# Odd-layer value projections, the second-half modulation and the early output projection moved to earlier head iterations

A Trainium2 kernel in raw Bass, reviewed for correctness before it was run.

## The reference

~~~python
import math
import jax, jax.numpy as jnp
from jax import lax
import numpy as np
D_MODEL = 1024
BATCH = 1
SEQ = 256
DEPTH = 2
CHUNK = 64
Q_BLOCK = 128
EPS = 1e-6
SB_HEAD_DIM = 64
SB_WIDTH = D_MODEL // 2
SB_HEADS = SB_WIDTH // SB_HEAD_DIM
CONV_WIDTH = D_MODEL // 2
CONV_KERNEL = 31
EVEN_IN = 3 * SB_WIDTH + 2 * CONV_WIDTH
EVEN_MIX = SB_WIDTH + CONV_WIDTH
DIFF_HEAD_DIM = 64
DIFF_HEADS = D_MODEL // (2 * DIFF_HEAD_DIM)
DIFF_V_DIM = 2 * DIFF_HEAD_DIM
DIFF_QK_WIDTH = DIFF_HEADS * 2 * DIFF_HEAD_DIM
ODD_IN = 2 * DIFF_QK_WIDTH + DIFF_HEADS * DIFF_V_DIM
ODD_MIX = DIFF_HEADS * DIFF_V_DIM
ALIBI_MAX_EXP = 8.0
N_GROUPS = 4
EXPERTS_PER_GROUP = 8
N_EXPERTS = N_GROUPS * EXPERTS_PER_GROUP
TOP_K = 2
D_EXPERT = D_MODEL // 2
MOE_BLOCK = 256
N_EVEN = (DEPTH + 1) // 2
N_ODD = DEPTH // 2
kernel_name = "hybrid_stickbreak_conformer_diffattn_hmoe"
def rmsnorm(x, g):
    x32 = x.astype(jnp.float32)
    y = x32 * lax.rsqrt(jnp.mean(x32 * x32, axis=-1, keepdims=True) + EPS)
    return (y * g.astype(jnp.float32)).astype(x.dtype)
def stick_breaking_attention(q, k, v):
    B, H, S, d = q.shape
    nb = S // Q_BLOCK
    scale = d ** -0.5
    qb = q.reshape(B, H, nb, Q_BLOCK, d).transpose(2, 0, 1, 3, 4)
    key_pos = jnp.arange(S)
    def block(args):
        q_blk, i = args
        z = jnp.einsum('bhqd,bhkd->bhqk', q_blk, k).astype(jnp.float32) * scale
        t = i * Q_BLOCK + jnp.arange(Q_BLOCK)
        causal = key_pos[None, :] < t[:, None]
        log_fail = jnp.where(causal, jax.nn.log_sigmoid(-z), 0.0)
        tail = lax.cumsum(log_fail, axis=3, reverse=True) - log_fail
        a = jnp.where(causal, jnp.exp(jax.nn.log_sigmoid(z) + tail), 0.0)
        return jnp.einsum('bhqk,bhkd->bhqd', a.astype(v.dtype), v)
    out = lax.map(block, (qb, jnp.arange(nb)))
    return out.transpose(1, 2, 0, 3, 4).reshape(B, H, S, d)
def conformer_conv(u, b_glu, dw, dw_b, ln_g, ln_b):
    u = u + b_glu
    a, g = jnp.split(u, 2, axis=-1)
    h = a * jax.nn.sigmoid(g)
    h = lax.conv_general_dilated(h, dw[:, None, :], window_strides=(1,),
                                 padding=[(CONV_KERNEL - 1, 0)],
                                 dimension_numbers=('NWC', 'WIO', 'NWC'),
                                 feature_group_count=CONV_WIDTH) + dw_b
    h32 = h.astype(jnp.float32)
    mu = jnp.mean(h32, axis=-1, keepdims=True)
    var = jnp.mean(jnp.square(h32 - mu), axis=-1, keepdims=True)
    h = ((h32 - mu) * lax.rsqrt(var + EPS) * ln_g.astype(jnp.float32) + ln_b.astype(jnp.float32)).astype(u.dtype)
    return jax.nn.silu(h)
def diff_attention(q1, q2, k1, k2, v, lam, slopes):
    B, H, S, d = q1.shape
    nb = S // Q_BLOCK
    scale = d ** -0.5
    key_pos = jnp.arange(S)
    def to_blocks(t):
        return t.reshape(B, H, nb, Q_BLOCK, d).transpose(2, 0, 1, 3, 4)
    def block(args):
        qa, qb, i = args
        t = i * Q_BLOCK + jnp.arange(Q_BLOCK)
        allowed = (key_pos[None, :] // CHUNK) <= (t[:, None] // CHUNK)
        dist = jnp.abs(t[:, None] - key_pos[None, :]).astype(jnp.float32)
        bias = jnp.where(allowed[None], -slopes[:, None, None] * dist[None], -jnp.inf)
        s1 = jnp.einsum('bhqd,bhkd->bhqk', qa, k1).astype(jnp.float32) * scale + bias
        s2 = jnp.einsum('bhqd,bhkd->bhqk', qb, k2).astype(jnp.float32) * scale + bias
        p = jax.nn.softmax(s1, axis=-1) - lam * jax.nn.softmax(s2, axis=-1)
        return jnp.einsum('bhqk,bhkd->bhqd', p.astype(v.dtype), v)
    out = lax.map(block, (to_blocks(q1), to_blocks(q2), jnp.arange(nb)))
    return out.transpose(1, 2, 0, 3, 4).reshape(B, H, S, DIFF_V_DIM)
def even_mixer(h, w_in, b_glu, dw, dw_b, ln_g, ln_b, w_out):
    B, S, _ = h.shape
    proj = h @ w_in
    def heads(t):
        return t.reshape(B, S, SB_HEADS, SB_HEAD_DIM).transpose(0, 2, 1, 3)
    q = heads(proj[..., :SB_WIDTH])
    k = heads(proj[..., SB_WIDTH:2 * SB_WIDTH])
    v = heads(proj[..., 2 * SB_WIDTH:3 * SB_WIDTH])
    a_out = stick_breaking_attention(q, k, v).transpose(0, 2, 1, 3).reshape(B, S, SB_WIDTH)
    b_out = conformer_conv(proj[..., 3 * SB_WIDTH:], b_glu, dw, dw_b, ln_g, ln_b)
    return jnp.concatenate([a_out, b_out], axis=-1) @ w_out
def odd_mixer(h, w_in, q_g, k_g, lq1, lk1, lq2, lk2, sub_g, w_out, lam_init, slopes):
    B, S, _ = h.shape
    proj = h @ w_in
    q = proj[..., :DIFF_QK_WIDTH].reshape(B, S, DIFF_HEADS, 2, DIFF_HEAD_DIM)
    k = proj[..., DIFF_QK_WIDTH:2 * DIFF_QK_WIDTH].reshape(B, S, DIFF_HEADS, 2, DIFF_HEAD_DIM)
    v = proj[..., 2 * DIFF_QK_WIDTH:].reshape(B, S, DIFF_HEADS, DIFF_V_DIM).transpose(0, 2, 1, 3)
    q = rmsnorm(q, q_g).transpose(0, 2, 3, 1, 4)
    k = rmsnorm(k, k_g).transpose(0, 2, 3, 1, 4)
    lam = (jnp.exp(jnp.sum(lq1.astype(jnp.float32) * lk1.astype(jnp.float32)))
           - jnp.exp(jnp.sum(lq2.astype(jnp.float32) * lk2.astype(jnp.float32))) + lam_init)
    o = diff_attention(q[:, :, 0], q[:, :, 1], k[:, :, 0], k[:, :, 1], v, lam, slopes)
    o = rmsnorm(o, sub_g) * (1.0 - lam_init)
    o = o.transpose(0, 2, 1, 3).reshape(B, S, ODD_MIX)
    return o @ w_out
def hierarchical_moe(h, w_group, b_group, w_router, b_router, w_gate, w_up, w_down):
    B, S, D = h.shape
    N = B * S
    xf = h.reshape(N, D)
    g_logits = (xf @ w_group).astype(jnp.float32) + b_group.astype(jnp.float32)
    g_prob = jax.nn.softmax(g_logits, axis=-1)
    g_idx = jnp.argmax(g_logits, axis=-1).astype(jnp.int32)
    g_w = jnp.take_along_axis(g_prob, g_idx[:, None], axis=-1)[:, 0]
    e_logits = ((xf @ w_router).astype(jnp.float32) + b_router.astype(jnp.float32)).reshape(N, N_GROUPS, EXPERTS_PER_GROUP)
    e_logits = jnp.take_along_axis(e_logits, g_idx[:, None, None], axis=1)[:, 0]
    top_v, top_i = lax.top_k(e_logits, TOP_K)
    e_w = jax.nn.softmax(top_v, axis=-1) * g_w[:, None]
    e_id = g_idx[:, None] * EXPERTS_PER_GROUP + top_i.astype(jnp.int32)
    flat_e = e_id.reshape(-1)
    flat_w = e_w.reshape(-1)
    flat_tok = jnp.repeat(jnp.arange(N, dtype=jnp.int32), TOP_K)
    order = jnp.argsort(flat_e)
    sorted_e = flat_e[order]
    counts = jnp.zeros(N_EXPERTS, jnp.int32).at[flat_e].add(1)
    padded = (counts + MOE_BLOCK - 1) // MOE_BLOCK * MOE_BLOCK
    pad_end = jnp.cumsum(padded)
    pad_start = pad_end - padded
    start = jnp.cumsum(counts) - counts
    dest = pad_start[sorted_e] + jnp.arange(N * TOP_K, dtype=jnp.int32) - start[sorted_e]
    n_blocks = -(-(N * TOP_K) // MOE_BLOCK) + N_EXPERTS
    P = n_blocks * MOE_BLOCK
    slot_tok = jnp.zeros(P, jnp.int32).at[dest].set(flat_tok[order])
    slot_w = jnp.zeros(P, jnp.float32).at[dest].set(flat_w[order])
    block_e = jnp.minimum(jnp.searchsorted(pad_end, jnp.arange(n_blocks) * MOE_BLOCK, side='right'),
                          N_EXPERTS - 1).astype(jnp.int32)
    xs = xf[slot_tok].reshape(n_blocks, MOE_BLOCK, D)
    def expert_block(args):
        xb, e = args
        return (jax.nn.silu(xb @ w_gate[e]) * (xb @ w_up[e])) @ w_down[e]
    ys = lax.map(expert_block, (xs, block_e)).reshape(P, D)
    out = jnp.zeros((N, D), ys.dtype).at[slot_tok].add(ys * slot_w[:, None].astype(ys.dtype))
    return out.reshape(B, S, D)
def setup_inputs(seed: int = 0) -> dict:
    key = jax.random.key(seed)
    ks = jax.random.split(key, 32)
    def nrm(k, shape, std):
        return jax.random.normal(k, shape, jnp.float32) * std
    D = D_MODEL
    return {
        "x": nrm(ks[0], (BATCH, SEQ, D), 1.0),
        "c": nrm(ks[1], (BATCH, D), 1.0),
        "w_ada": nrm(ks[2], (DEPTH, D, 6 * D), 0.5 * D ** -0.5),
        "b_ada": nrm(ks[3], (DEPTH, 6 * D), 0.02),
        "mix_norm_g": 1.0 + nrm(ks[4], (DEPTH, D), 0.02),
        "ffn_norm_g": 1.0 + nrm(ks[5], (DEPTH, D), 0.02),
        "even_w_in": nrm(ks[6], (N_EVEN, D, EVEN_IN), D ** -0.5),
        "conv_b_glu": nrm(ks[7], (N_EVEN, 2 * CONV_WIDTH), 0.02),
        "conv_dw": nrm(ks[8], (N_EVEN, CONV_KERNEL, CONV_WIDTH), CONV_KERNEL ** -0.5),
        "conv_dw_b": nrm(ks[9], (N_EVEN, CONV_WIDTH), 0.02),
        "conv_ln_g": 1.0 + nrm(ks[10], (N_EVEN, CONV_WIDTH), 0.02),
        "conv_ln_b": nrm(ks[11], (N_EVEN, CONV_WIDTH), 0.02),
        "even_w_out": nrm(ks[12], (N_EVEN, EVEN_MIX, D), EVEN_MIX ** -0.5),
        "odd_w_in": nrm(ks[13], (N_ODD, D, ODD_IN), D ** -0.5),
        "qk_norm_q": 1.0 + nrm(ks[14], (N_ODD, DIFF_HEAD_DIM), 0.02),
        "qk_norm_k": 1.0 + nrm(ks[15], (N_ODD, DIFF_HEAD_DIM), 0.02),
        "lambda_q1": nrm(ks[16], (N_ODD, DIFF_HEAD_DIM), 0.1),
        "lambda_k1": nrm(ks[17], (N_ODD, DIFF_HEAD_DIM), 0.1),
        "lambda_q2": nrm(ks[18], (N_ODD, DIFF_HEAD_DIM), 0.1),
        "lambda_k2": nrm(ks[19], (N_ODD, DIFF_HEAD_DIM), 0.1),
        "diff_sub_g": 1.0 + nrm(ks[20], (N_ODD, DIFF_V_DIM), 0.02),
        "odd_w_out": nrm(ks[21], (N_ODD, ODD_MIX, D), ODD_MIX ** -0.5),
        "moe_w_group": nrm(ks[22], (DEPTH, D, N_GROUPS), D ** -0.5),
        "moe_b_group": nrm(ks[23], (DEPTH, N_GROUPS), 0.01),
        "moe_w_router": nrm(ks[24], (DEPTH, D, N_EXPERTS), D ** -0.5),
        "moe_b_router": nrm(ks[25], (DEPTH, N_EXPERTS), 0.01),
        "moe_w_gate": nrm(ks[26], (DEPTH, N_EXPERTS, D, D_EXPERT), D ** -0.5),
        "moe_w_up": nrm(ks[27], (DEPTH, N_EXPERTS, D, D_EXPERT), D ** -0.5),
        "moe_w_down": nrm(ks[28], (DEPTH, N_EXPERTS, D_EXPERT, D), D_EXPERT ** -0.5),
    }
def reference(x, c, w_ada, b_ada, mix_norm_g, ffn_norm_g, even_w_in, conv_b_glu, conv_dw,
              conv_dw_b, conv_ln_g, conv_ln_b, even_w_out, odd_w_in, qk_norm_q, qk_norm_k,
              lambda_q1, lambda_k1, lambda_q2, lambda_k2, diff_sub_g, odd_w_out,
              moe_w_group, moe_b_group, moe_w_router, moe_b_router, moe_w_gate, moe_w_up,
              moe_w_down):
    slopes = jnp.exp2(-ALIBI_MAX_EXP * jnp.arange(1, DIFF_HEADS + 1, dtype=jnp.float32) / DIFF_HEADS)
    c_act = jax.nn.silu(c)
    for layer in range(DEPTH):
        mod = c_act @ w_ada[layer] + b_ada[layer]
        sh1, sc1, g1, sh2, sc2, g2 = jnp.split(mod[:, None, :], 6, axis=-1)
        h = rmsnorm(x, mix_norm_g[layer]) * (1.0 + sc1) + sh1
        j = layer // 2
        if layer % 2 == 0:
            y = even_mixer(h, even_w_in[j], conv_b_glu[j], conv_dw[j], conv_dw_b[j],
                           conv_ln_g[j], conv_ln_b[j], even_w_out[j])
        else:
            lam_init = 0.8 - 0.6 * math.exp(-0.3 * layer)
            y = odd_mixer(h, odd_w_in[j], qk_norm_q[j], qk_norm_k[j], lambda_q1[j], lambda_k1[j],
                          lambda_q2[j], lambda_k2[j], diff_sub_g[j], odd_w_out[j], lam_init, slopes)
        x = x + g1 * y
        h = rmsnorm(x, ffn_norm_g[layer]) * (1.0 + sc2) + sh2
        x = x + g2 * hierarchical_moe(h, moe_w_group[layer], moe_b_group[layer], moe_w_router[layer],
                                      moe_b_router[layer], moe_w_gate[layer], moe_w_up[layer],
                                      moe_w_down[layer])
    return x
_drawn_inputs = setup_inputs
def setup_inputs(seed=0):
    import zlib
    import numpy as np
    out = dict(_drawn_inputs(seed))
    spreads = {}
    factors = {'mix_norm_g': 6.591,
     'ffn_norm_g': 3.586,
     'conv_b_glu': 8.0,
     'conv_dw_b': 5.384,
     'conv_ln_g': 6.438,
     'conv_ln_b': 8.0,
     'qk_norm_q': 8.0,
     'qk_norm_k': 8.0,
     'diff_sub_g': 24.813,
     'moe_b_group': 6.073,
     'moe_b_router': 4.92}
    for name, (base, spread) in spreads.items():
        noise = np.random.default_rng([zlib.crc32(name.encode()), seed]).standard_normal(out[name].shape)
        drawn = base * np.exp(spread * noise) if base else spread * noise
        out[name] = __import__('jax').numpy.asarray(drawn.astype(out[name].dtype))
    for name, factor in factors.items():
        out[name] = (out[name] * factor).astype(out[name].dtype)
    return out
~~~

## The kernel before

This version failed with a data race:

~~~text
RaceCondition: Single-core race (core 0)
WRITE(h_or_mix_T) without proper synchronization with prior op READ(h_or_mix_T) which is PE instruction #1799, but this WRITE is only synchronized with PE instructions through #1798.
Prior Instruction I-4961 :  PE Matmult wait:S[v_out]>=3 out=[dt.float32@psum_set+3072:[[4096, 128], [1, 512]]] in=[dt.float32@weight_ring_set+512:[[32768, 128], [1, 512]], dt.float32@h_or_mix_T_set+128:[[2048, 128], [1, 128]]] start_tensor_calc=True stop_tensor_calc=False tile_size=(128, 128) tile_position=(0, 0) 
Current Instruction I-2348 : DVE TensorScalarPtr wait:S[o_rstd]>=1 out=[dt.float32@h_or_mix_T_set:[[2048, 128], [1, 256]]] in=[dt.float32@psum_set+1536:[[4096, 128], [1, 256]], dt.float32@small_cols_set+23:[[32, 128], [1, 1]], dt.float32@phase_region_set+8704:[[9984, 128], [1, 256]]] op0=AluOpType.mult reverse0=False op1=AluOpType.mult reverse1=False apply_transpose=False is_tensor_scalar_addr=False is_scalar_tensor_tensor=True is_tensor_tensor_scan=False negate_second_output=False  update:S[o_out]++1
~~~

Parts that the change does not touch are left out, as marked.

~~~python
import math
from contextlib import ExitStack
import concourse.bass as bass
from concourse import mybir
P = 128
F32 = mybir.dt.float32
BF16 = mybir.dt.bfloat16
I32 = mybir.dt.int32
U32 = mybir.dt.uint32
ALU = mybir.AluOpType
ACT = mybir.ActivationFunctionType
AX = mybir.AxisListType
EPS = 1e-6
FAR = 1.0e6
NEG = -1.0e30
LOWEST = -3.0e38
SIGMOID_FLOOR = -43.0
def build_trunk(nc, x, c, w_ada, b_ada, mix_norm_g, ffn_norm_g, even_w_in, conv_b_glu, conv_dw, conv_dw_b,
                conv_ln_g, conv_ln_b, even_w_out, odd_w_in, qk_norm_q, qk_norm_k, lambda_q1, lambda_k1,
                lambda_q2, lambda_k2, diff_sub_g, odd_w_out, moe_w_group, moe_b_group, moe_w_router,
                moe_b_router, moe_w_gate, moe_w_up, moe_w_down, out):
    _, S, D = x.shape
    TB = S // P
    KD = D // P
    TAPS, CONV = conv_dw.shape[1:]
    CB = CONV // P
    PAD = TAPS - 1
    HD = 64
    NPAIR = (even_w_in.shape[2] - 2 * CONV) // 3 // P
    NH = D // P
    NG = moe_w_group.shape[2]
    NE, _, F = moe_w_gate.shape[1:]
    EPG = NE // NG
    KF = F // P
    SLOT = 32
    WIDE = P // SLOT
    EP = NE // WIDE
    SLOT2 = 64
    EP2 = NE // 2
    ROUNDS = -(-(S - SLOT) // SLOT2)
    LAM0 = 0.8 - 0.6 * math.exp(-0.3)
    QSCALE = HD ** -0.5
    NL = 8 + NE
    HALF = 512
    RING = 4
    ADA_FIRST = 6
    UNROLL = 2
    QUARTER = KD * F // 4
    FIRST_ORDER = (1, 2, 3, 0)
    ctx = ExitStack()
    with ctx:
        def sb(name, shape, dt=F32):
            return ctx.enter_context(nc.sbuf_tensor(name, shape, dt))
        def sem(name):
            return ctx.enter_context(nc.semaphore(name))
        RINGT = sb("weight_ring", [P, RING, 8 * 1024])
        X = sb("x_tokens", [P, TB, D])
        HT = sb("h_or_mix_T", [P, KD, S])
        GATE = sb("gate_rows", [P, 2, D])
        PART = sb("ada_partials", [P, 4, 256])
        ROWS = PART[:, :, :].rearrange("p g n -> p (g n)")
        SHIFT = sb("shift", [P, 4, KD])
        SCALE = sb("scale", [P, 4, KD])
        GAIN = sb("norm_gain", [P, 4, KD])
        BADA = sb("ada_bias", [P, 12, KD])
        CCOL = sb("cond_cols", [P, 3, KD])
        IDENT = sb("ident", [P, P])
        NEGS = sb("neg_tri_and_one", [P, 2, P])
        NEGTRI, NEGONE = NEGS[:, 0, :], NEGS[:, 1, :]
        ONES = sb("ones", [P, P])
        BEFORE = sb("before", [P, P], BF16)
        ALL = sb("all_ones", [P, P], BF16)
        HEADSUM = sb("head_sum", [P, P])
        SLOTNO = sb("slot_number", [P, P])
        EXPNO = sb("expert_number", [P, NE])
        GRPNO = sb("group_of_expert", [P, NE])
        NDIST = sb("neg_distance", [P, 3 * P])
        CV1 = sb("conv_taps", [P, TAPS * CB])
        CV2 = sb("small_cols", [P, 32])
        EPSC = CV2[:, 31:32]
        WR = sb("router_w", [P, 2, KD, NL])
        RB = sb("router_b", [P, 2, NL])
        LAMV = sb("lambda_rows", [P, 4, HD])
        LAM = sb("lambda", [P, 8])
        STAT = sb("norm_stat", [P, 6])
        OWN = sb("own_column", [P, 32])
        LGS = sb("router_logits", [P, TB, NL])
# ... lines 88 to 92 left out
        RT = sb("route_scratch", [P, 12, TB])
        EXPSEL = sb("chosen_experts", [P, TB, 2])
        EXPW = sb("chosen_weights", [P, TB, 2])
        ONEHOT = sb("expert_onehot", [P, 2, TB, NE])
        CHOSEN = sb("expert_chosen", [P, TB, NE], BF16)
        RANK = sb("rank_in_expert", [P, TB, 2])
        POS = sb("slot_of_token", [P, TB, 2])
        POST = sb("slot_scratch", [P, 3, TB, 2])
        CNT = sb("largest_count", [P, 1])
        CNTI = sb("largest_count_int", [P, 1], I32)
        U = sb("phase_region", [P, 9984])
# ... lines 104 to 113 left out
        EXTRA = part_of(0, KD * F)
        XN = part_of(4096, TB, KD, P)
# ... lines 116 to 118 left out
        CIN = part_of(3072, CB, S + PAD)
        CSQ = part_of(3072, CB, S)
        CACC = part_of(4288, CB, S)
        SPe = part_of(5312, 2, 2, 3 * P)
        PRe = part_of(6848, 2, 2, 3 * P)
        RSTD = part_of(8384, S)
        WRG = part_of(9216, 2, KD, NG)
        WRE = part_of(9280, 2, KD, NE)
        CROW = part_of(6848, 2, P)
        CREP = part_of(8640, KD, 32)
        CREP1 = NEGS[:, :, :].rearrange("p a (k n) -> p (a k) n", n=32)
        QTo = part_of(0, NH, S)
        KTo = part_of(2048, NH, S)
        Vo = part_of(4096, TB, D)
        SCo = part_of(6144, 2, 2, 3 * P)
        PRo = part_of(7680, 3 * P)
# ... lines 135 to 137 left out
        BIAS = part_of(9216, 2, 3 * P)
        STo = ONEHOT[:, 0, :, :]
        PICK = part_of(8960, KD, 32)
        XT = HT[:, :, :].rearrange("p k s -> p (k s)").rearrange("p (a k q) -> p a k q", a=2, k=KD)
        SG = part_of(6144, 2, TB, P)
        WRS = part_of(6656, KD, NL)
        TH = part_of(6656, F)
        HIDDEN = PART[:, :, :].rearrange("p g n -> p (g n)").rearrange("p (a k q) -> p a k q", a=2, k=KF)
        HID, HIDT = HIDDEN[:, 0], HIDDEN[:, 1]
        YS = part_of(7168, D)
        EM = part_of(8192, TB, NE)
        SW = part_of(8448, TB, P)
        SWT = part_of(8704, 2, TB, P)
        TMPA = part_of(9216, TB, P)
        TMPB = part_of(9472, TB, P)
        TMPC = part_of(9728, TB, P)
        PS = ctx.enter_context(nc.psum_tensor("psum", [P, 8, 512], F32))
# ... lines 155 to 160 left out
        router_in = sem("router_in")
        router_packed = sem("router_packed")
        rows_in = sem("rows_in")
        vectors_in = sem("vectors_in")
        gate_bias_in = sem("gate_bias_in")
        pool_step = sem("pool_step")
        consts_ready = sem("consts_ready")
        dve_step = sem("dve_step")
        act_step = sem("act_step")
        cond_exp = sem("cond_exp")
        cond_in_place = sem("cond_in_place")
        cond_negated = sem("cond_negated")
        ada_summed = sem("ada_summed")
        ada_weighted = sem("ada_weighted")
        weight_step = sem("weight_step")
        ada_copied = sem("ada_copied")
        ada_joined = sem("ada_joined")
        ada_ready = sem("ada_ready")
        rows_turned = sem("rows_turned")
        cols_ready = sem("cols_ready")
        norm_stat = sem("norm_stat")
        xn_ready = sem("xn_ready")
        xn_turned = sem("xn_turned")
        h_dve = sem("h_dve")
        h_act = sem("h_act")
        proj_done = sem("proj_done")
        qkv_out = sem("qkv_out")
        glu_out = sem("glu_out")
        glu_exp = sem("glu_exp")
        z_ready = sem("z_ready")
        softlog = sem("softlog")
# ... lines 192 to 215 left out
        qk_out = sem("qk_out")
        v_out = sem("v_out")
        lam_sum = sem("lam_sum")
        lam_exp = sem("lam_exp")
# ... lines 220 to 267 left out
        ADA_ORDER = (0, 1, 2, 6, 3, 7, 4, 5, 9, 10, 11)
        WEIGHTED = (8, 9)
        ADA_BANK = (4, 5, 4, 5, 5, 3, 5, 4, 7, 4, 6, 5)
        JOIN_BANK = {2: 4, 5: 4, 8: 7, 11: 5}
        COPIED = (2, 6, 7, 5, 11)
        PART_SLOT = {2: 0, 6: 2, 7: 3, 5: 1, 11: 1}
        ADA_HEAD = ADA_ORDER[:8]
# ... lines 275 to 287 left out
        TURNS = [(1, 3, 0, 2), (1, 3, 0, 2)]
        MOE0 = [len(head_slabs), len(head_slabs) + 6 * EP + len(mid_slabs)]
        MID0 = MOE0[0] + 6 * EP
        assert (6 * UNROLL) % RING == 0 and EP % UNROLL == 0
        GROUP = 6 * UNROLL // RING
        ADDS = 4 * (EP + 1) + 1
        SPOT = ([slab[2] for slab in head_slabs] + list(TURNS[0]) * (6 * EP // RING)
# ... lines 295 to 308 left out
        def landed(n, half):
            return 16 * sum(home(m, h) == home(n, half) for m in range(n + 1) for h in range(2)
                            if (m, h) <= (n, half) and not (m in MOE0 and h == 0))
        def occupant(n):
            return max(m for m in range(n) if SPOT[m] == SPOT[n])
# ... lines 314 to 332 left out
        down_src = moe_w_down.rearrange("l e (p k) n -> l p e (k n)", k=KF)
        def wide(n, cols=1024):
            return place(n)[:, 0:KD * cols].rearrange("p (k n) -> p k n", k=KD)
        def pair_slab(n):
# ... lines 337 to 358 left out
        def _(sp):
# ... lines 360 to 377 left out
            LAST = 6 * EP - 2
# ... lines 379 to 440 left out
            with nc.allow_non_contiguous_dma(reason="small vectors"):
                for n in range(1, len(head_slabs)):
# ... lines 443 to 445 left out
                    if n in (1, 4):
                        L = n // 4
# ... lines 448 to 463 left out
            for u in range(4):
                h, t = divmod(u, 2)
                sp.wait_ge(x_added, 2 * ADDS - 4 + u + 1)
                sp.dma_start(out[0, t * P:(t + 1) * P, h * HALF:(h + 1) * HALF],
                             X[:, t, h * HALF:(h + 1) * HALF]).then_inc(out_stored, 16)
            sp.wait_ge(out_stored, 16 * 4)
        @block.gpsimd
# ... lines 471 to 522 left out
        def _(act):
# ... lines 524 to 562 left out
            def take_turned(stage, t):
                act.wait_ge(xn_turned, 4 * stage + 2 * t + 2)
                bank = turned_banks(stage, t)[1]
                a.copy(HT[:, KD // 2:KD, t * P:(t + 1) * P], PS[:, bank, :].rearrange("p (k q) -> p k q", q=P)).then_inc(h_act, 1)
            def modulate(stage, t):
                act.wait_ge(ada_ready, 3 * stage + 2)
# ... lines 569 to 574 left out
            def copy_partials(n):
                act.wait_ge(ada_summed, sums_by(n))
                a.copy(PART[:, PART_SLOT[n], :], PS[:, ADA_BANK[n], 0:256]).then_inc(ada_copied, 1)
            act.wait_ge(x_in, 16)
            act.wait_ge(consts_ready, 1)
# ... lines 580 to 595 left out
            def take_projection(u):
                act.wait_ge(proj_done, u + 1)
                if u < 10:
                    ins = a.copy(Ve[:, u - 8, :], PS[:, u % 4, :])
                elif u < 14:
                    ins = a.mul(QTe[:, u - 10, :], PS[:, u % 4, 0:S], QSCALE)
                else:
                    ins = a.copy(KTe[:, u - 14, :], PS[:, u % 4, 0:S])
                ins.then_inc(qkv_out, 1)
            def sigmoid(t, done):
# ... lines 606 to 623 left out
            def take_heads(i):
                act.wait_ge(pv_done, i + 1)
                a.copy(HT[:, i, :], PS[:, 7, 0:S]).then_inc(heads_out, 1)
            def probabilities(i):
                act.wait_ge(logs_min, i + 1)
# ... lines 629 to 650 left out
            def moe(L):
# ... lines 652 to 673 left out
                with act.Fori(0, EP // UNROLL) as i:
                    for j in range(UNROLL):
# ... lines 676 to 679 left out
                        act.wait_ge(weights_turned, n + 1)
                        a.copy(SWT[:, j % 2, :, :].rearrange("p t s -> p (t s)"), PS[:, 5, 0:TB * P]).then_inc(weightsT_ready, 1)
                        act.wait_ge(hidden_turned, n + 1)
                        a.copy(HIDT[:, :, :].rearrange("p k s -> p (k s)"), PS[:, 4, :]).then_inc(hiddenT_ready, 1)
                m = more[L]
                act.wait_ge(count_ready, L + 1)
                count = act.value_load(CNTI[0:1, 0:1], min_val=0, max_val=S)
                with act.If(count > SLOT):
                    with act.Fori(0, EP2 * ROUNDS) as step:
                        act.wait_ge(m["gate"], step + 1)
                        a.activation(TH[:, :], PS[:, 0, :], ACT.Tanh, scale=0.5).then_inc(m["tanh"], 1)
                        act.wait_ge(m["turned"], step + 1)
                        a.copy(SWT[:, 0, :, :].rearrange("p t s -> p (t s)"), PS[:, 5, 0:TB * P]).then_inc(m["copied"], 1)
                        a.copy(HIDT[:, :, :].rearrange("p k s -> p (k s)"), PS[:, 4, :]).then_inc(m["copied"], 1)
                    act.wait_ge(m["added"], 4 * EP2 * ROUNDS)
            moe(0)
# ... lines 696 to 699 left out
            for t in range(TB):
                modulate(2, t)
            def exps(h):
                act.wait_ge(scores_max, h + 1)
                for cc in range(2):
                    for t in range(TB):
                        v = SCo[:, h % 2, cc, t * P:(1 + 2 * t) * P]
                        k = 2 * cc + t
                        ins = a.activation(v, v, ACT.Exp, bias=STo[:, h % 2, 4 + k:5 + k], accum_out=STo[:, h % 2, 8 + k:9 + k])
                        ins.then_inc(scores_exp, 1)
            act.wait_ge(lam_sum, 1)
            a.activation(LAM[:, 2:4], LAM[:, 0:2], ACT.Exp).then_inc(lam_exp, 1)
            def take_values(n):
                act.wait_ge(proj_done, 18 + 16 + n + 1)
                half, t = divmod(n, 2)
                a.copy(Vo[:, t, half * HALF:(half + 1) * HALF], PS[:, 6 if n else 7, :]).then_inc(v_out, 1)
            for u in range(18):
                if u < 16:
                    act.wait_ge(proj_done, 18 + u + 1)
                    if u >= 2:
                        act.wait_ge(qk_mean, u - 1)
                    a.activation(SQo[u % 2][:, :], PS[:, u % 4, 0:S], ACT.Square).then_inc(qk_squared, 1)
                if 1 <= u <= 16:
                    w = u - 1
                    act.wait_ge(qk_mean, w + 1)
                    if w >= 2:
                        act.wait_ge(qk_out, w - 1)
                    link(a.activation(RSo[w % 2][:, :], PS[:, 4 + w % 2, 0:S], ACT.Ln, scale=1.0 / HD, bias=EPSC[:, 0:1]))
                    a.activation(RSo[w % 2][:, :], RSo[w % 2][:, :], ACT.Exp, scale=-0.5).then_inc(qk_rstd, 1)
                if u >= 16:
                    take_values(u - 16)
            exps(0)
            exps(1)
            def out_rstd(h):
                act.wait_ge(o_mean, h + 1)
                if h:
                    act.wait_ge(o_out, h)
                link(a.activation(RSo[0][:, :], PS[:, 7, 0:S], ACT.Ln, scale=1.0 / P, bias=EPSC[:, 0:1]))
                a.activation(RSo[0][:, :], RSo[0][:, :], ACT.Exp, scale=-0.5).then_inc(o_rstd, 1)
            for h in range(NH):
                act.wait_ge(diff_turned, h + 1)
                a.copy(PTo[:, :], PS[:, 2, 0:3 * P]).then_inc(diffT_ready, 1)
                if h:
                    out_rstd(h - 1)
                if h + 2 < NH:
                    exps(h + 2)
                if h in (0, 2):
                    take_values(2 + h // 2)
                act.wait_ge(o_done, h + 1)
                a.activation(SQo[0][:, :], PS[:, 3, 0:S], ACT.Square).then_inc(o_squared, 1)
            out_rstd(NH - 1)
            moe(1)
        @block.vector
        def _(dve):
            v = nc.vector
            steps = [0]
            def link(ins):
                steps[0] += 1
                ins.then_inc(dve_step, 1)
                dve.wait_ge(dve_step, steps[0])
            dve.wait_ge(cond_in, 16)
            v.tensor_scalar(CCOL[:, 1, :], CCOL[:, 0, :], SIGMOID_FLOOR, None, ALU.max).then_inc(cond_negated, 1)
            dve.wait_ge(cond_exp, 1)
# ... lines 763 to 765 left out
            v.tensor_copy(CREP[:, :, :], CCOL[:, 1, :].unsqueeze(2).broadcast_to([P, KD, 32])).then_inc(cond_in_place, 1)
            def take_modulation(n):
                L, j = divmod(n, 6)
                st = 2 * L + j // 3
# ... lines 770 to 785 left out
                else:
# ... lines 787 to 790 left out
                    else:
                        dve.wait_ge(gate_bias_in, 32)
                    link(v.tensor_tensor(row[:, 0:HALF], PS[:, 6, :], row[:, 0:HALF], ALU.add))
                    v.tensor_tensor(row[:, HALF:D], PS[:, JOIN_BANK[n], :], row[:, HALF:D], ALU.add).then_inc(ada_ready, 1)
            def normalise(stage, t):
                dve.wait_ge(norm_stat, 2 * stage + t + 1)
                v.tensor_scalar(XN[:, t, :, :], X[:, t, :].rearrange("p (q k) -> p k q", k=KD),
                                STAT[:, 2 + t:3 + t], None, ALU.mult).then_inc(xn_ready, 1)
            def modulate(stage, t):
# ... lines 800 to 802 left out
                for k in range(KD // 2):
                    ins = v.tensor_scalar(HT[:, k, t * P:(t + 1) * P], PS[:, bank, k * P:(k + 1) * P], SCALE[:, stage, k:k + 1],
                                          SHIFT[:, stage, k:k + 1], ALU.mult, ALU.add)
                ins.then_inc(h_dve, 1)
            def add_mixed(L, t):
                dve.wait_ge(ada_ready, 9 if L else 3)
                for h in range(2):
                    u = 2 * t + h
                    dve.wait_ge(wout_done, 4 * L + u + 1)
                    y = PS[:, mixed_banks[u], :]
                    link(v.tensor_tensor(y, y, GATE[:, 0, h * HALF:(h + 1) * HALF], ALU.mult))
                    xs = X[:, t, h * HALF:(h + 1) * HALF]
                    v.tensor_tensor(xs, y, xs, ALU.add).then_inc(x_mixed, 1)
            dve.wait_ge(consts_ready, 1)
# ... lines 817 to 819 left out
            dve.wait_ge(norm_in[0], 16 * 3)
            take_modulation(0)
            dve.wait_ge(rows_turned, 2)
            v.tensor_copy(CV1[:, :], PS[:, 6, 0:TAPS * CB]).then_inc(cols_ready, 1)
            v.tensor_copy(CV2[:, 0:23], PS[:, 6, P:P + 23]).then_inc(cols_ready, 1)
            take_modulation(1)
            for t in range(TB):
                modulate(0, t)
# ... lines 828 to 867 left out
            EARLY = 28
# ... lines 869 to 871 left out
            soft_plus(1)
            take_modulation(2)
            floor_logs(0)
            conv_taps(EARLY + 1, EARLY + 2)
            floor_logs(1)
            take_modulation(3)
            conv_taps(EARLY + 2, TAPS)
            soft_plus(2)
            soft_plus(3)
            floor_logs(2)
            floor_logs(3)
            take_modulation(4)
            dve.wait_ge(conv_mean, 1)
            for b in range(CB):
# ... lines 886 to 924 left out
            def moe(L):
# ... lines 926 to 1023 left out
                with dve.Fori(0, EP // UNROLL) as i:
                    for j in range(UNROLL):
# ... lines 1026 to 1050 left out
                        for h in range(2):
                            dve.wait_ge(down_done, n * 2 + (h + 1))
                            v.tensor_tensor(YS[:, h * HALF:(h + 1) * HALF], PS[:, 6 + h, :],
                                            GATE[:, 1, h * HALF:(h + 1) * HALF], ALU.mult).then_inc(y_ready, 1)
                add_combined(4 * (EP + 1) * L + 4 * EP)
                m = more[L]
                count = dve.value_load(CNTI[0:1, 0:1], min_val=0, max_val=S)
                per_round, per_pair = 8, 12
                with dve.If(count > SLOT):
                    v.tensor_scalar(RANK[:, :, :], RANK[:, :, :], float(SLOT2 - SLOT), None, ALU.add).then_inc(m["dve"], 1)
                    with dve.Fori(0, ROUNDS) as r:
# ... lines 1062 to 1069 left out
                        with dve.Fori(0, EP2) as q:
# ... lines 1071 to 1102 left out
                            for h in range(2):
                                v.tensor_tensor(YS[:, h * HALF:(h + 1) * HALF], PS[:, 6 + h, :],
                                                GATE[:, 1, h * HALF:(h + 1) * HALF], ALU.mult).then_inc(m["dve"], 1)
                            for u in range(4):
                                t, h = divmod(u, 2)
                                dve.wait_ge(m["combined"], step * 4 + (u + 1))
                                xs = X[:, t, h * HALF:(h + 1) * HALF]
                                v.tensor_tensor(xs, PS[:, u, :], xs, ALU.add).then_inc(m["added"], 1)
                    dve.wait_ge(m["added"], 4 * EP2 * ROUNDS)
# ... lines 1112 to 1121 left out
            def weigh(n, lo, hi):
                s = slab_index("ada", n)
                for k in range(lo, hi):
                    if k == 0:
                        dve.wait_ge(slab_in[SPOT[s]], landed(s, 0))
                        if n == 9:
                            dve.wait_ge(ada_joined, 3)
                        ins = v.tensor_scalar(ROWS, wide(s)[:, k, :], CCOL[:, 1, k:k + 1], None, ALU.mult)
                    else:
                        if k == ADA_FIRST:
                            dve.wait_ge(rest_in[SPOT[s]], landed(s, 1))
                        dve.wait_ge(weight_step, weighted[0])
                        ins = v.scalar_tensor_tensor(out=ROWS, in0=wide(s)[:, k, :], scalar=CCOL[:, 1, k:k + 1], in1=ROWS,
                                                     op0=ALU.mult, op1=ALU.add)
                    if k < KD - 1:
# ... lines 1137 to 1140 left out
            for u in range(16):
# ... lines 1142 to 1147 left out
                if u == 13:
                    take_modulation(8)
                if u > 13:
                    weigh(9, 2 * (u - 14), 2 * (u - 13))
            weigh(9, 4, KD)
            def biased(h):
                dve.wait_ge(scores_done, h + 1)
                dve.wait_ge(head_bias, h + 1)
                if h >= 2:
                    dve.wait_ge(diff_ready, 2 * (h - 1))
                for cc in range(2):
                    for t in range(TB):
                        at = slice(t * P, (1 + 2 * t) * P)
                        k = 2 * cc + t
                        ins = v.tensor_tensor_reduce(SCo[:, h % 2, cc, at], PS[:, cc, at], BIAS[:, h % 2, at],
                                                     1.0, LOWEST, ALU.add, ALU.max, STo[:, h % 2, k:k + 1])
                link(ins)
                v.tensor_scalar(STo[:, h % 2, 4:8], STo[:, h % 2, 0:4], -1.0, None, ALU.mult).then_inc(scores_max, 1)
            def head_out(h):
                dve.wait_ge(o_rstd, h + 1)
                v.scalar_tensor_tensor(out=HT[:, h, :], in0=PS[:, 3, 0:S], scalar=CV2[:, 23:24], in1=RSo[0][:, :],
                                       op0=ALU.mult, op1=ALU.mult).then_inc(o_out, 1)
            biased(0)
            biased(1)
            take_modulation(9)
            for h in range(NH):
                dve.wait_ge(scores_exp, 4 * (h + 1))
                st = STo[:, h % 2, :]
                link(v.reciprocal(st[:, 12:16], st[:, 8:12]))
                v.tensor_scalar(st[:, 16:18], st[:, 14:16], LAM[:, 5:6], None, ALU.mult)
                if h >= 1:
                    dve.wait_ge(diff_turned, h)
                for t in range(TB):
                    at = slice(t * P, (1 + 2 * t) * P)
                    ins = v.tensor_scalar(SCo[:, h % 2, 0, at], SCo[:, h % 2, 0, at], st[:, 12 + t:13 + t], None, ALU.mult)
                link(ins)
                for t in range(TB):
                    at = slice(t * P, (1 + 2 * t) * P)
                    v.scalar_tensor_tensor(out=PRo[:, at], in0=SCo[:, h % 2, 1, at], scalar=st[:, 16 + t:17 + t],
                                           in1=SCo[:, h % 2, 0, at], op0=ALU.mult, op1=ALU.add).then_inc(diff_ready, 1)
                if h == 4:
                    take_modulation(10)
                if h + 2 < NH:
                    biased(h + 2)
                if h:
                    head_out(h - 1)
            head_out(NH - 1)
            moe(1)
        @block.tensor
        def _(pe):
            def mm(out_, lhsT, rhs, first, last, **kw):
                return pe.matmul(out_, lhsT, rhs, start=first, stop=last, **kw)
            def slab_ready(n):
                pe.wait_ge(slab_in[SPOT[n]], landed(n, 0))
            def rest_ready(n):
                pe.wait_ge(rest_in[SPOT[n]], landed(n, 1))
            def modulation_sums(n, lo=0, hi=KD):
                s = slab_index("ada", n)
                if lo == 0:
                    slab_ready(s)
                    if n in (0, 10):
                        pe.wait_ge(cond_in_place, 1 + n // 10)
# ... lines 1210 to 1214 left out
                for k in range(lo, hi):
                    if k == ADA_FIRST:
                        rest_ready(s)
                    for g in range(4):
                        ins = mm(PS[32 * g:32 * g + 32, ADA_BANK[n], 0:256], cond[:, k, :], wide(s)[:, k, 256 * g:256 * g + 256],
                                 k == 0, k == KD - 1, skip_group_check=True)
                if hi == KD:
# ... lines 1222 to 1224 left out
            def add_rows(n):
                pe.wait_ge(ada_weighted, WEIGHTED.index(n) + 1)
                if n == 8:
                    for half in range(2):
                        ins = mm(PS[:, 6 + half, :], ONES[:, :], ROWS[:, half * HALF:(half + 1) * HALF], True, True)
                    ins.then_inc(ada_joined, 1)
                else:
# ... lines 1232 to 1260 left out
            def h_in_place(stage, blocks):
                pe.wait_ge(h_dve, 2 * stage + blocks)
                pe.wait_ge(h_act, 2 * stage + blocks)
            def project_T(bank, w, cols, first_of=None, tiles=range(KD)):
                for k in tiles:
                    if first_of is not None and k == KD // 2:
                        rest_ready(first_of)
                    ins = mm(PS[:, bank, 0:S], w[:, k, cols:cols + P], HT[:, k, :], k == 0, k == KD - 1,
                             skip_group_check=True)
                return ins
            def project(bank, w, cols, t, first_of=None):
                for k in range(KD):
                    if first_of is not None and k == KD // 2:
                        rest_ready(first_of)
                    ins = mm(PS[:, bank, :], HT[:, k, t * P:(t + 1) * P], w[:, k, cols:cols + HALF], k == 0, k == KD - 1)
                return ins
            mixed = {}
            def mix_out(L, u, blocks):
# ... lines 1279 to 1285 left out
                for k in blocks:
                    ins = mm(PS[:, mixed_banks[u], :], HT[:, k, t * P:(t + 1) * P], wide(slab)[:, k, h * HALF:(h + 1) * HALF],
                             not done, len(done) == KD - 1, skip_group_check=True)
                    done.add(k)
                    if u == 3 and k == KD // 2 - 1:
                        ins.then_inc(out_half, 1)
                if len(done) == KD:
# ... lines 1293 to 1301 left out
            for half in range(2):
                if half == 1:
                    rest_ready(s)
                for u in range(CB):
                    for tokens in (slice(0, P), slice(P, S)) if u == 0 and half == 0 else (slice(0, S),):
                        if half == 0:
                            h_in_place(0, tokens.stop // P)
                        for k in range(half * KD // 2, (half + 1) * KD // 2):
                            ins = mm(PS[:, u, tokens], wide(s)[:, k, HALF + u * P:HALF + (u + 1) * P], HT[:, k, tokens],
                                     k == 0 and tokens.start == 0, k == KD - 1, skip_group_check=True)
                    if half == 1:
                        ins.then_inc(proj_done, 1)
            for u in range(CB, 18):
# ... lines 1315 to 1323 left out
                if u < 8:
                    ins = project_T(u % 4, wide(s, CONV), (u - 4) * P, first_of)
                elif u < 10:
                    ins = project(u % 4, wide(s), 0, u - 8)
                else:
                    ins = project_T(u % 4, wide(s), (u - 10) * P, first_of)
                ins.then_inc(proj_done, 1)
                if u in (9, 12):
# ... lines 1332 to 1403 left out
            def moe(L):
# ... lines 1405 to 1483 left out
                def narrow_last(slabs, later):
                    for k, (arrived, land, w) in enumerate(quarters(slabs)):
                        pe.wait_ge(arrived, later + land)
                        for h in range(2):
                            for e in range(WIDE):
                                ins = mm(PS[e * SLOT:(e + 1) * SLOT, 6 + h, :], HIDT[:, k, e * SLOT:(e + 1) * SLOT],
                                         w[:, e, h * HALF:(h + 1) * HALF], k == 0, k == KF - 1, skip_group_check=True)
                            if k == KF - 1:
                                ins.then_inc(down_done, 1)
# ... lines 1493 to 1500 left out
                def narrow_pair(w, h, done):
                    for k in range(KF):
                        for e in range(2):
                            ins = mm(PS[e * SLOT2:(e + 1) * SLOT2, 6 + h, :], HIDT[:, k, e * SLOT2:(e + 1) * SLOT2],
                                     w[:, e, k * D + h * HALF:k * D + (h + 1) * HALF], k == 0, k == KF - 1,
                                     skip_group_check=True)
                    ins.then_inc(done, 1)
# ... lines 1508 to 1515 left out
                def combine(buf, done, y):
                    for u in range(4):
# ... lines 1518 to 1520 left out
                        if u >= 2:
                            pe.wait_ge(x_added, done + u - 1)
                        mm(PS[:, 4 + t, :], SWT[:, buf, t, :], YS[:, h * HALF:(h + 1) * HALF], True, True).then_inc(combined, 1)
                pe.wait_ge(ada_copied, copies_by(6 * L + 5))
                pe.wait_ge(xn_ready, 2 * stage + 2)
# ... lines 1526 to 1576 left out
                with pe.If(count > SLOT):
                    pe.wait_ge(x_added, ADDS * (L + 1))
                    with pe.Fori(0, ROUNDS) as r:
                        with pe.Fori(0, EP2) as q:
# ... lines 1581 to 1595 left out
                            for u in range(4):
                                t, h = divmod(u, 2)
                                mm(PS[:, u, :], SWT[:, 0, t, :], YS[:, h * HALF:(h + 1) * HALF],
                                   True, True).then_inc(m["combined"], 1)
                    pe.wait_ge(m["added"], 4 * EP2 * ROUNDS)
# ... lines 1601 to 1613 left out
                    pe.wait_ge(scores_max, h)
                for t in range(TB):
                    for cc in range(2):
                        r = slice(cc * HD, (cc + 1) * HD)
                        ins = mm(PS[:, cc, t * P:(1 + 2 * t) * P], QTo[r, h, t * P:(t + 1) * P],
                                 KTo[r, h, 0:(t + 1) * P], True, True, skip_group_check=True)
                ins.then_inc(scores_done, 1)
            def project_values(n, tiles):
                s = slab_index("odd_in", 2)
                half, t = divmod(n, 2)
                if n == 0:
                    slab_ready(s)
                    rest_ready(s)
                    pe.wait_ge(ada_ready, 9)
                if n > 1 and tiles[0] == 0:
                    pe.wait_ge(v_out, n)
                for k in tiles:
                    ins = mm(PS[:, 6 if n else 7, :], HT[:, k, t * P:(t + 1) * P], wide(s)[:, k, half * HALF:(half + 1) * HALF],
                             k == 0, k == KD - 1, skip_group_check=True)
                if tiles[-1] == KD - 1:
                    ins.then_inc(proj_done, 1)
            FORE, AFT = range(KD // 2), range(KD // 2, KD)
            for u in range(16):
                s = slab_index("odd_in", 0 if u < 8 else 1)
                if u in (0, 8):
                    slab_ready(s)
                if u >= 4:
                    pe.wait_ge(qk_out, u - 3)
                first_of = s if u == 8 else None
                if u == 13:
                    add_rows(8)
                if u == 0:
                    for w in range(4):
                        project_T(w, wide(s), w * P, None, range(KD // 2))
                    rest_ready(s)
                if u < 4:
                    ins = project_T(u, wide(s), u * P, None, range(KD // 2, KD))
                else:
                    ins = project_T(u % 4, wide(s), (u % 8) * P, first_of)
                ins.then_inc(proj_done, 1)
                if u:
                    head_sums(u - 1)
            project_values(0, FORE)
            head_sums(15)
            project_values(0, AFT)
            project_values(1, FORE)
            scores(0)
            project_values(1, AFT)
            scores(1)
            add_rows(9)
            def head_mean(h):
                pe.wait_ge(o_squared, h + 1)
                mm(PS[:, 7, 0:S], ONES[:, :], SQo[0][:, :], True, True, skip_group_check=True).then_inc(o_mean, 1)
            early = {4: range(0, 2), 5: range(2, 4), 6: range(4, 5), 7: range(5, 6)}
            for h in range(NH):
                pe.wait_ge(diff_ready, 2 * (h + 1))
                if h:
                    pe.wait_ge(diffT_ready, h)
                for n in range(3):
                    ins = pe.transpose(PS[:, 2, n * P:(n + 1) * P], PRo[:, n * P:(n + 1) * P], IDENT[:, :])
                ins.then_inc(diff_turned, 1)
                if h:
                    head_mean(h - 1)
                if h + 2 < NH:
                    scores(h + 2)
                if h < 3:
                    n = 2 + (h > 0)
                    for tiles in (((FORE, AFT), (FORE,), (AFT,))[h]):
                        project_values(n, tiles)
                if h == 3:
                    pe.wait_ge(v_out, 4)
                    modulation_sums(10)
                if h in early:
                    pe.wait_ge(o_out, early[h].stop)
                    for u in range(2):
                        mix_out(1, u, early[h])
                pe.wait_ge(diffT_ready, h + 1)
                if h:
                    pe.wait_ge(o_out, h)
                else:
                    pe.wait_ge(v_out, 2)
                mm(PS[:, 3, 0:S], Vo[:, 0, h * P:(h + 1) * P], PTo[:, 0:S], True, True, skip_group_check=True)
                mm(PS[:, 3, P:S], Vo[:, 1, h * P:(h + 1) * P], PTo[:, S:S + P], False, True,
                   skip_group_check=True).then_inc(o_done, 1)
            pe.wait_ge(o_out, NH - 1)
# ... lines 1699 to 1706 left out
N_ROWS = 6 + 4
N_VECTORS = 2 + 4 + 4
_INS = ["x", "c", "w_ada", "b_ada", "mix_norm_g", "ffn_norm_g", "even_w_in", "conv_b_glu", "conv_dw", "conv_dw_b",
# ... lines 1710 to 1712 left out
def kernel(**inputs):
# ... lines 1714 to 1718 left out
    for name in _INS:
        a = np.ascontiguousarray(inputs[name])
        arrays[f"in_{name}"] = a
        args.append(nc.dram_tensor(f"in_{name}", a.shape, mybir.dt.from_np(a.dtype), kind="ExternalInput").ap())
    result = nc.dram_tensor("out", inputs["x"].shape, F32, kind="ExternalOutput").ap()
# ... lines 1724 to 1727 left out
~~~

## The change

The change fills idle TensorE time in the differential-attention loop. The first half of value projection 2 is issued before the loop, projection 3 runs whole at head 1, modulation 10 is summed at head 2, and the output projection starts at head 3. Projection 0 moves to bank 6 and projection 1 to bank 7, so projection 2 needs only the first value copy. A new semaphore, `first_tile_read`, lets the first head's output overwrite tile 0 of `HT` once the last value projection has read it.

~~~diff
--- before.py
+++ after.py
@@ -172,8 +172,9 @@
         cond_negated = sem("cond_negated")
         ada_summed = sem("ada_summed")
         ada_weighted = sem("ada_weighted")
         weight_step = sem("weight_step")
+        first_tile_read = sem("first_tile_read")
         ada_copied = sem("ada_copied")
         ada_joined = sem("ada_joined")
         ada_ready = sem("ada_ready")
         rows_turned = sem("rows_turned")
@@ -711,9 +712,9 @@
             a.activation(LAM[:, 2:4], LAM[:, 0:2], ACT.Exp).then_inc(lam_exp, 1)
             def take_values(n):
                 act.wait_ge(proj_done, 18 + 16 + n + 1)
                 half, t = divmod(n, 2)
-                a.copy(Vo[:, t, half * HALF:(half + 1) * HALF], PS[:, 6 if n else 7, :]).then_inc(v_out, 1)
+                a.copy(Vo[:, t, half * HALF:(half + 1) * HALF], PS[:, 6 if n != 1 else 7, :]).then_inc(v_out, 1)
             for u in range(18):
                 if u < 16:
                     act.wait_ge(proj_done, 18 + u + 1)
                     if u >= 2:
@@ -742,10 +743,10 @@
                 if h:
                     out_rstd(h - 1)
                 if h + 2 < NH:
                     exps(h + 2)
-                if h in (0, 2):
-                    take_values(2 + h // 2)
+                if h < 2:
+                    take_values(2 + h)
                 act.wait_ge(o_done, h + 1)
                 a.activation(SQo[0][:, :], PS[:, 3, 0:S], ACT.Square).then_inc(o_squared, 1)
             out_rstd(NH - 1)
             moe(1)
@@ -1164,8 +1165,10 @@
                 link(ins)
                 v.tensor_scalar(STo[:, h % 2, 4:8], STo[:, h % 2, 0:4], -1.0, None, ALU.mult).then_inc(scores_max, 1)
             def head_out(h):
                 dve.wait_ge(o_rstd, h + 1)
+                if h == 0:
+                    dve.wait_ge(first_tile_read, 1)
                 v.scalar_tensor_tensor(out=HT[:, h, :], in0=PS[:, 3, 0:S], scalar=CV2[:, 23:24], in1=RSo[0][:, :],
                                        op0=ALU.mult, op1=ALU.mult).then_inc(o_out, 1)
             biased(0)
             biased(1)
@@ -1184,14 +1187,14 @@
                 for t in range(TB):
                     at = slice(t * P, (1 + 2 * t) * P)
                     v.scalar_tensor_tensor(out=PRo[:, at], in0=SCo[:, h % 2, 1, at], scalar=st[:, 16 + t:17 + t],
                                            in1=SCo[:, h % 2, 0, at], op0=ALU.mult, op1=ALU.add).then_inc(diff_ready, 1)
-                if h == 4:
-                    take_modulation(10)
                 if h + 2 < NH:
                     biased(h + 2)
                 if h:
                     head_out(h - 1)
+                if h == 2:
+                    take_modulation(10)
             head_out(NH - 1)
             moe(1)
         @block.tensor
         def _(pe):
@@ -1625,12 +1628,14 @@
                     slab_ready(s)
                     rest_ready(s)
                     pe.wait_ge(ada_ready, 9)
                 if n > 1 and tiles[0] == 0:
-                    pe.wait_ge(v_out, n)
+                    pe.wait_ge(v_out, (1, 3)[n - 2])
                 for k in tiles:
-                    ins = mm(PS[:, 6 if n else 7, :], HT[:, k, t * P:(t + 1) * P], wide(s)[:, k, half * HALF:(half + 1) * HALF],
+                    ins = mm(PS[:, 6 if n != 1 else 7, :], HT[:, k, t * P:(t + 1) * P], wide(s)[:, k, half * HALF:(half + 1) * HALF],
                              k == 0, k == KD - 1, skip_group_check=True)
+                    if n == 3 and k == 0:
+                        ins.then_inc(first_tile_read, 1)
                 if tiles[-1] == KD - 1:
                     ins.then_inc(proj_done, 1)
             FORE, AFT = range(KD // 2), range(KD // 2, KD)
             for u in range(16):
@@ -1660,12 +1665,13 @@
             scores(0)
             project_values(1, AFT)
             scores(1)
             add_rows(9)
+            project_values(2, FORE)
             def head_mean(h):
                 pe.wait_ge(o_squared, h + 1)
                 mm(PS[:, 7, 0:S], ONES[:, :], SQo[0][:, :], True, True, skip_group_check=True).then_inc(o_mean, 1)
-            early = {4: range(0, 2), 5: range(2, 4), 6: range(4, 5), 7: range(5, 6)}
+            early = {3: range(0, 1), 4: range(1, 3), 5: range(3, 4), 6: range(4, 5), 7: range(5, 6)}
             for h in range(NH):
                 pe.wait_ge(diff_ready, 2 * (h + 1))
                 if h:
                     pe.wait_ge(diffT_ready, h)
@@ -1675,13 +1681,13 @@
                 if h:
                     head_mean(h - 1)
                 if h + 2 < NH:
                     scores(h + 2)
-                if h < 3:
-                    n = 2 + (h > 0)
-                    for tiles in (((FORE, AFT), (FORE,), (AFT,))[h]):
-                        project_values(n, tiles)
-                if h == 3:
+                if h == 0:
+                    project_values(2, AFT)
+                if h == 1:
+                    project_values(3, range(KD))
+                if h == 2:
                     pe.wait_ge(v_out, 4)
                     modulation_sums(10)
                 if h in early:
                     pe.wait_ge(o_out, early[h].stop)
~~~

## The check

The check is the build for the chip, then a run in the instruction-level simulator with its race detector on. The run must end, and the outputs must be finite and agree with the reference within bounds. The ways it can end:

A. it passes
B. a data race: two accesses to the same memory (SBUF, PSUM or DRAM) that nothing orders, a PSUM bank conflict among them
C. a semaphore race: a wait that different increments can meet, or an increment or clear that is not ordered with a wait and can change what the wait sees
D. deadlock or hang: instructions wait on each other for ever, whether the build finds the cycle, the simulator stops, or the run times out
E. NaN or inf turns up in an output or on the way
F. wrong values: finite, but they differ from the reference by more than the check allows
G. a read of memory that was never written or still holds another tile's data, or an access out of bounds
H. the build refuses the kernel: no space, an operand or instruction that the hardware rules do not allow, or a check of the builder such as low-precision accumulation
I. the chip stops the program with an error

## The review, before the run

**HT, the buffer of the earlier failure.** `head_out(h)` overwrites `HT[:, h, :]`, and value projections read every tile.
- The last readers are the eight matmuls of `project_values(3, range(KD))` at PE h=1.
- `head_out(0)` runs at DVE h=1. `o_rstd` covers PE only through `head_mean(0)`, and `biased(3)` only through `scores(3)`; projection 3 comes after both.
- The new `dve.wait_ge(first_tile_read, 1)` is met only by the n=3, k=0 matmul. Matmuls complete in order, so every earlier read of tile 0 is covered too.
- `head_out(1)` runs at DVE h=2, behind `biased(4)`. That waits for `scores_done` 5, which PE raises at h=2 after all of projection 3. Tiles 1 to 7 are therefore safe without a further semaphore.

**Bank 6.** Its users in order are `add_rows(8)`, n=0, n=2, n=3, and modulation 10.
- n=0 waits `ada_ready` 9. `take_modulation(8)` raises it after its linked read of bank 6 and with its read of bank 7.
- n=2 waits `v_out` 1, the copy of n=0. n=3 waits `v_out` 3, the copy of n=2. `modulation_sums(10)` waits `v_out` 4.
- ACT copies 0, 1, 2, 3 in that order, so the counts are exact.
- Both sides choose the bank with `6 if n != 1 else 7`.
- Projection 2 stays open in bank 6 from before the loop until h=0. Only transposes (bank 2) and `scores(2)` (banks 0 and 1) come between, so no other start flag clears it.

**Bank 7.** n=1 is copied at `v_out` 2. PE waits for that value before PV at h=0, and `head_mean(0)` follows at h=1.

**Vo.** Heads 0 to 3 need copies 0 and 1 (`v_out` 2). Heads 4 to 7 need copies 2 and 3, and PE waits `v_out` 4 at h=2.

**Deadlock, h=1.** Projection 3 needs copy 2, which ACT makes at h=0 before its wait on `o_done`. `first_tile_read` fires before PE waits `o_out` 1. ACT's copy 3 waits `proj_done` 38, raised by that same projection. No cycle.

**Deadlock, h=2.** `take_modulation(10)` sits after `head_out(1)`. PE reaches `modulation_sums(10)` after `scores(4)` and needs nothing that DVE does later. PE's following `o_out` 2 wait is met by `head_out(1)`, ahead of the modulation. No cycle.

**Early output projection.** Ranges 0; 1–2; 3; 4; 5 cover the same blocks as before, each once. The waits are `o_out` 1, 3, 4, 5, 6, and each is reached by the previous iteration's own PV wait.
- `mixed_banks` is not shown. Banks 0 to 3 and 7 are busy in the loop, so 4, 5 or 6 remain.
- Bank 4's last reader is `take_modulation(9)`, before `head_out(0)` in DVE order.
- Bank 5's last reader is ACT's `Ln` for w=15, before copy 1.
- Bank 6 would also be ordered: PE's `diff_ready` 8 wait at h=3 follows DVE's `take_modulation(10)` at the end of h=2.

**Ring slots (least trust).** The DMA release code, `mix_out`'s slab waits and the second `cond_in_place` increment are not shown. The ada-10 slab is now needed at h=2 and the output slab at h=3, one iteration sooner each. Projection 3 also frees its weights one iteration sooner (h=1), and modulation 10 frees its slab at h=2. Later users keep the same relative order, so a new cycle would need a release tied to something from h=2 or later.

**Small points.**
- `first_tile_read` goes on the k=0 matmul and `proj_done` on the k=7 one. An increment on a non-last matmul already exists for `out_half`.
- `ada_ready` order stays 9, then 10.
- The accumulation order of k does not change, so the values do not either.
- One more semaphore is unlikely to exceed the 256 that the Trainium skill's main page gives per core.

Chances: A 0.80, B 0.08, C 0.02, D 0.05, E 0.005, F 0.02, G 0.01, H 0.01, I 0.005.

Forecast: A

## The result

The version passed the check. It also gave the right result on a Trainium2 chip.

## Why

**The earlier failure names the missing edge.** The tool reported a write to `h_or_mix_T_set` at offset 0, with `wait:S[o_rstd]>=1`. That is `head_out(0)` writing tile 0 of `HT`.

The read was PE #1799, a matmul with `start_tensor_calc=True` and input `h_or_mix_T_set+128`. Offset 128 means k=0 and t=1. The output `psum_set+3072` is bank 6, the weight offset 512 is half 1, and the wait is `v_out` 3. `half, t = divmod(n, 2)` then gives n=3, so this is the first matmul of projection 3.

The tool also said that the write was ordered only through #1798. In the old code at PE h=1, `scores(3)` comes directly before `project_values(3, FORE)`. DVE takes that count in `biased(3)`, so its knowledge of PE ended one instruction too early.

**The new edge.** In the new version projection 3 still follows `scores(3)`, so the same gap exists. It is closed by `if n == 3 and k == 0:` with `ins.then_inc(first_tile_read, 1)`, and by `dve.wait_ge(first_tile_read, 1)` in `head_out(0)`. Only one instruction raises the semaphore. Two slips would have undone this (not run):
- Raising it for n == 2 would let the wait pass before projection 3 reads tile 0, and the same race would return.
- Issuing projection 3 after `pe.wait_ge(o_out, h)` in h=1 would hang. PE would wait for `o_out` 1, which stands ahead of its read, while DVE stood in `head_out(0)` waiting for that read.

**Tiles 1 to 7 need no semaphore of their own.** Projection 3 runs whole at h=1. `head_out(1)` runs at DVE h=2 after `biased(4)`, which waits for `scores_done` 5. PE raises that in `scores(4)` at h=2, behind all eight matmuls.

**Banks and copy counts changed together.** Projections 0, 2 and 3 use bank 6 and projection 1 uses bank 7, by `6 if n != 1 else 7` on both PE and ACT. `pe.wait_ge(v_out, (1, 3)[n - 2])` therefore names the copy that frees bank 6 each time. Had the old banks stayed, projection 1 would lie in bank 6, and a wait for `v_out` 1 would let projection 2 overwrite it before its copy (not run).

Projection 2 is left half accumulated in bank 6 at loop entry. Between its halves PE issues transposes into bank 2 and scores into banks 0 and 1, so no start flag reaches bank 6.

**Waits that could have closed a cycle.**
- At h=0, ACT places `take_values(2)` before its wait on `o_done` 1. PE places the second half of projection 2 before its PV matmuls.
- At h=1, PE's `v_out` 3 is met by that h=0 copy.
- At h=2, DVE raises its `diff_ready` counts, runs `biased(4)` and `head_out(1)`, and only then takes modulation 10. In the code shown, PE's way to `modulation_sums(10)` needs nothing that DVE does later; the second `cond_in_place` increment, which the sums wait for, is in lines left out.
- Taking modulation 10 at the end of DVE h=1 should hang. PE needs `diff_ready` 6 before it reaches the sums, and DVE raises that at h=2 (not run; the wait inside `take_modulation` is in lines left out).

**Early output projection.** The new ranges cover blocks 0 to 5 once each, as the old ones did. Each wait, `o_out` 1, 3, 4, 5 and 6, is no greater than what the PV step of the iteration before already required.

**What is not settled.** No run removes one part of the change, so the failed version is the only run that bears on the need for the new semaphore, and it differs in more than that. The ring's release code, `mixed_banks` and parts of `take_modulation` and `mix_out` are left out. That they hold rests on the passing check and the correct chip result.

## On a chip

The Trainium skill's PSUM page says that the chip does not arbitrate two engines on one bank and quadrant, and that a start flag clears the bits of the whole bank in the quadrants written, with no error for lost partial sums. The check counts a PSUM bank conflict as a race and compares the values, so a simulator pass bears on both points for bank 6, which holds half of projection 2 across loop entry, but it is not a run on silicon. Here the chip run gave the right result, which supports the ordering read from the code but shows nothing about other inputs.

## The review in hindsight

The forecast was right. The step that decided it was the HT paragraph: "`o_rstd` covers PE only through `head_mean(0)`, and `biased(3)` only through `scores(3)`; projection 3 comes after both." That is the gap the tool reported as "only synchronized with PE instructions through #1798", and the review then showed that the new wait closes it and that `scores_done` 5 covers the other tiles.

It worked from loop order alone and did not match the read in the old message to projection 3. The offsets in the message, `h_or_mix_T_set+128`, `weight_ring_set+512` and `psum_set+3072`, would have confirmed n=3, k=0 directly, which would have made the argument firmer.

Its place of least trust, the ring slots, rested on lines left out and turned out sound. Giving B a chance of 0.08 was reasonable for a change made right after a race in the same buffer.

## What to carry to other kernels

When work on one engine is moved and another engine later overwrites its input, find the last increment the writer has waited for and list every read issued after it. A race message that gives "through" one instruction and names the next shows exactly where that knowledge ends. Put the new increment on the last read of the bytes at risk, where that engine's reads complete in order, as matmuls do; reads by another engine or a DMA need their own ordering. Check that the reading engine reaches the increment before it waits for the writer. When a buffer's bank assignment changes, recompute each copy count that frees the bank.
